# A change to a kernel

A Trainium2 kernel in raw Bass. Each change is traced through the code before it is run; then its result is given, and at the end why.

## The inputs

From the reference program:

~~~python
D_MODEL = 1024
BATCH = 1
SEQ = 256
DEPTH = 1
HEAD_DIM = 64
H_SB = 6
H_MOBA = 5
H_DSA = 5
W_SB = H_SB * HEAD_DIM
W_MOBA = H_MOBA * HEAD_DIM
W_DSA = H_DSA * HEAD_DIM
MOBA_BLOCK = 256
MOBA_TOPK = 3
MOBA_Q_CHUNK = 64
DSA_TOPK_MAX = 256
IDX_HEADS = 8
IDX_DIM = 64
Q_BLOCK = 128
D_FF = -(-8 * D_MODEL // (3 * 256)) * 256
N_BRANCH = 3
D_IN = 3 * W_SB + 3 * W_MOBA + 3 * W_DSA + IDX_HEADS * IDX_DIM + IDX_DIM + IDX_HEADS + N_BRANCH * D_MODEL
RMS_EPS = 1e-6
NEG_BIG = -1e30
ALIBI_HEADS = H_MOBA + H_DSA
kernel_name = "hybrid_sb_moba_dsa_adaln_sandwich"
_drawn_inputs = setup_inputs
def setup_inputs(seed: int = 0) -> dict:
    key = jax.random.key(seed)
    ks = jax.random.split(key, 16)
    nrm = lambda k, shape, s: jax.random.normal(k, shape, jnp.float32) * s
    L, D = DEPTH, D_MODEL
    return {
        "x": nrm(ks[0], (BATCH, SEQ, D), 1.0),
        "c": nrm(ks[1], (BATCH, D), 1.0),
        "w_ada": nrm(ks[2], (L, D, 6 * D), 0.5 * D ** -0.5),
        "b_ada": nrm(ks[3], (L, 6 * D), 0.01),
        "g_pre_mix": 1.0 + nrm(ks[4], (L, D), 0.02),
        "g_post_mix": 1.0 + nrm(ks[5], (L, D), 0.02),
        "w_in": nrm(ks[6], (L, D, D_IN), D ** -0.5),
        "b_gate": nrm(ks[7], (L, N_BRANCH * D), 0.01),
        "w_proj_sb": nrm(ks[8], (L, W_SB, D), W_SB ** -0.5),
        "w_proj_moba": nrm(ks[9], (L, W_MOBA, D), W_MOBA ** -0.5),
        "w_proj_dsa": nrm(ks[10], (L, W_DSA, D), W_DSA ** -0.5),
        "w_o": nrm(ks[11], (L, D, D), D ** -0.5),
        "g_pre_ffn": 1.0 + nrm(ks[12], (L, D), 0.02),
        "g_post_ffn": 1.0 + nrm(ks[13], (L, D), 0.02),
        "w_up": nrm(ks[14], (L, D, 2 * D_FF), D ** -0.5),
        "w_down": nrm(ks[15], (L, D_FF, D), D_FF ** -0.5),
    }
def setup_inputs(seed=0):
    import zlib
    import numpy as np
    out = dict(_drawn_inputs(seed))
    spreads = {}
    factors = {'b_ada': 2.875,
     'g_pre_mix': 2.873,
     'g_post_mix': 8.0,
     'b_gate': 21.505,
     'g_pre_ffn': 22.579,
     'g_post_ffn': 33.176}
    for name, (base, spread) in spreads.items():
        noise = np.random.default_rng([zlib.crc32(name.encode()), seed]).standard_normal(out[name].shape)
        drawn = base * np.exp(spread * noise) if base else spread * noise
        out[name] = __import__('jax').numpy.asarray(drawn.astype(out[name].dtype))
    for name, factor in factors.items():
        out[name] = (out[name] * factor).astype(out[name].dtype)
    return out
~~~

## The kernel

This version passes the check below. Parts that the changes do not touch are left out, as marked.

~~~python
from contextlib import ExitStack
import concourse.bass as bass
from concourse import mybir
F32 = mybir.dt.float32
F32R = mybir.dt.float32r
ALU = mybir.AluOpType
ACT = mybir.ActivationFunctionType
AX_X = mybir.AxisListType.X
P = 128
D = 1024
KC = D // P
S = 256
TT = S // P
HD = 64
H_SB, H_MB, H_DS, H_IX = 6, 5, 5, 8
W_SB, W_MB, W_DS, W_IX = H_SB * HD, H_MB * HD, H_DS * HD, H_IX * HD
FF = 2816
TOPK = min(256, S // 4)
EPS = 1e-6
SCALE = HD ** -0.5
# ... lines 21 to 23 left out
SLOPES = [2.0 ** (-8.0 * (i + 1) / (H_MB + H_DS)) for i in range(H_MB + H_DS)]
CAUSAL = 3 * P
BANK = 512
# ... lines 27 to 29 left out
T_QIX, T_KIX, T_QMB, T_KMB, T_QSB, T_KSB, T_QDS, T_KDS = 0, 4, 5, 8, 11, 14, 17, 20
# ... lines 31 to 42 left out
FSTEP = 2 * P
N_FFN = FF // FSTEP
# ... lines 45 to 56 left out
def mix_units():
    units = []
# ... lines 59 to 90 left out
def y_done(t, n):
    return PROJ_DONE[-1] + 3 * t + 2 + n
O_CHUNK = {"mb": [3, 3, 4, 4, 7], "sb": [0, 0, 1, 1, 2, 2], "ds": [5, 5, 6, 6, 8]}
N_OCH = 9
FULL_OCH = 7
BRANCH_CHUNKS = {"sb": [0, 1, 2], "mb": [3, 4, 7], "ds": [5, 6, 8]}
HEADS = [("mb", h, T_QMB, T_KMB, V_MB) for h in range(H_MB)]
HEADS += [("sb", h, T_QSB, T_KSB, V_SB) for h in range(H_SB)]
HEADS += [("ds", h, T_QDS, T_KDS, V_DS) for h in range(H_DS)]
N_HEADS = len(HEADS)
HEAD_START = 14
HEAD_EVERY = 2
SCORES_AT = {HEAD_START + HEAD_EVERY * n: n for n in range(N_HEADS)}
EXP_AT = {u + 1: n for u, n in SCORES_AT.items()}
NORM_AT = {u + 2: n for u, n in SCORES_AT.items()}
# ... lines 106 to 118 left out
SOFT_NO = {n: i for i, n in enumerate(n for n in range(N_HEADS) if HEADS[n][0] != "sb")}
SB_FIRST = H_MB
SB_NO = {n: i for i, n in enumerate(n for n in range(N_HEADS) if HEADS[n][0] == "sb")}
def z_place(n):
    branch, h = HEADS[n][0:2]
    if branch == "mb":
        return 2 + n % 2
    if branch == "sb":
        return 2 + h % 4
    return (5, 4, 2, 3, 2)[h]
# ... lines 129 to 158 left out
VEC_GATE, VEC_ADA, VEC_PRE_MIX, VEC_POST_MIX, VEC_PRE_FFN, VEC_POST_FFN, VEC_END = (
# ... lines 160 to 175 left out
def decoder_layer(nc, x, c, w_ada, b_ada, g_pre_mix, g_post_mix, w_in, b_gate, w_proj_sb,
                  w_proj_moba, w_proj_dsa, w_o, g_pre_ffn, g_post_ffn, w_up, w_down, out):
    ctx = ExitStack()
    with ctx:
        def sb(name, shape, dt=F32, scope=ctx):
            return scope.enter_context(nc.sbuf_tensor(name, shape, dt))
        def sem(name):
            return ctx.enter_context(nc.semaphore(name))
        raw = [sb(f"raw{i}", [P, KC * BANK]) for i in range(2)]
        whi = [sb(f"whi{i}", [P, KC * BANK], F32R) for i in range(2)]
        wlo = [sb(f"wlo{i}", [P, KC * BANK], F32R) for i in range(2)]
        xt = sb("xt", [P, TT, D])
        hcut = sb("hcut", [P, KC, 2, S], F32R)
        hhi, hlo = hcut[:, :, 0, :], hcut[:, :, 1, :]
# ... lines 190 to 196 stand in the diff
        ccol = sb("ccol", [P, KC])
        csil_all = sb("csil", [P, KC + 1])
        csil = csil_all[:, 0:KC]
        pick = sb("pick", [P, 2])
# ... lines 201 to 207 stand in the diff
        qscale = sb("qscale", [P, 6])
        mix = ExitStack()
        v = sb("v", [P, TT, D], scope=mix)
        qk = sb("qk", [P, 3 * KC, S], scope=mix)
        gates = qk
        ohi = sb("ohi", [P, N_OCH, S], F32R, scope=mix)
        olo = sb("olo", [P, FULL_OCH, S], F32R, scope=mix)
        acc = sb("acc", [P, 2 * D], scope=mix)
# ... lines 216 to 222 stand in the diff
        work = sb("work", [P, CAUSAL], scope=mix)
        wixt = work[0:HD + H_IX, 0:S]
        wix = sb("wix", [P, TT, H_IX], scope=mix)
        vecs = sb("vecs", [P, VEC_END], scope=mix)
        top8 = sb("top8", [P, TT, 8], scope=mix)
        bufa = [sb(f"bufa{i}", [P, CAUSAL], scope=mix) for i in range(2)]
        bufp = [sb(f"bufp{i}", [P, CAUSAL], scope=mix) for i in range(2)]
        buft = [sb(f"buft{i}", [P, CAUSAL], scope=mix) for i in range(2)]
        squares0 = [acc[:, D * t:D * (t + 1)] for t in range(TT)]
        htmp, rootrow = [b[:, 0:S] for b in bufp], buft[0][:, 0:S]
        smax = sb("smax", [P, 2, TT], scope=mix)
        ssum = sb("ssum", [P, 2, TT], scope=mix)
        mix.close()
        early = ExitStack()
        sb("early_pad", [P, (TT + 3 * KC // 4 + N_OCH // 4) * D + (N_OCH % 4 + FULL_OCH) * S], scope=early)
        wo_early = sb("wo_early", [P, 2, D], F32R, scope=early)
# ... lines 239 to 248 stand in the diff
        start.close()
        ffn = ExitStack()
        gb = [None] + [sb(f"gb{g}", [P, D], scope=ffn) for g in (1, 2)]
        draw = [sb(f"draw{i}", [P, 2, D], scope=ffn) for i in range(2)]
        dhi = [sb(f"dhi{i}", [P, 2, D], F32R, scope=ffn) for i in range(2)]
        dlo = [sb(f"dlo{i}", [P, 2, D], F32R, scope=ffn) for i in range(2)]
        fsil = [sb(f"fsil{i}", [P, 2, S], scope=ffn) for i in range(2)]
        usum = sb("usum", [P, 2, S], scope=ffn)
        fhi = [sb(f"fhi{i}", [P, 2, S], F32R, scope=ffn) for i in range(2)]
        flo = [sb(f"flo{i}", [P, 2, S], F32R, scope=ffn) for i in range(2)]
        ffn.close()
        psum = ctx.enter_context(nc.psum_tensor("psum", [P, 8, BANK], F32))
        bank = [psum[:, i, :] for i in range(8)]
        B_UNIT, B_Z, B_T, B_O, B_ADA = 0, 2, 4, 6, 7
        B_Y = ((6, 0), (4, 6))
        B_TURNED = (2, 4)
        B_UP = ((2, 3), (0, 1))
# ... lines 266 to 277 left out
        x_in, c_in, stored = [sem(f"x_in{t}") for t in range(TT)], sem("c_in"), sem("stored")
        consts, qscale_set = sem("consts"), sem("qscale_set")
        w_hi, w_lo = sem("w_hi"), sem("w_lo")
        units = sem("units")
# ... lines 282 to 288 left out
        ss_ready, var_ready, sqrt_ready, xn_ready = sem("ss_ready"), sem("var_ready"), sem("sqrt_ready"), sem("xn_ready")
        x_turned, h_act, h_dve, h_hi, h_lo = sem("x_turned"), sem("h_act"), sem("h_dve"), sem("h_hi"), sem("h_lo")
        wix_turned, wix_ready, dve_scaled = sem("wix_turned"), sem("wix_ready"), sem("dve_scaled")
        col_ready = sem("col_ready")
        ones_set, gate_in, gate_bias_in, gate_done, gate_hi, gate_lo, gate_ready = (
            sem("ones_set"), sem("gate_in"), sem("gate_bias_in"), sem("gate_done"), sem("gate_hi"), sem("gate_lo"), sem("gate_ready"))
        gain_turned, grow_ready = sem("gain_turned"), sem("grow_ready")
        gain_out, gain_in = [None, sem("gain_out1"), sem("gain_out2")], [None, sem("gain_in1"), sem("gain_in2")]
        vec_in, vec_turned, vec_ready = sem("vec_in"), sem("vec_turned"), sem("vec_ready")
        logits, relu_ready, score_added, score_masked = (sem("logits"), sem("relu_ready"), sem("score_added"),
# ... lines 299 to 310 stand in the diff
        gate_summed, u_summed = sem("gate_summed"), sem("u_summed")
        block = ctx.enter_context(nc.Block())
        x_dram = x.rearrange("b (t p) d -> p (b t) d", p=P)
# ... lines 314 to 371 left out
        def _(sp):
# ... lines 373 to 392 left out
            def load(b):
                dst, arrived = raw[b % 2], raw_in[b % 2]
# ... lines 395 to 435 left out
            for i in range(2):
# ... lines 437 to 439 left out
                if i == 0:
                    sp.wait_ge(units, BLOCK_DONE[B_WO - 1])
# ... lines 442 to 457 left out
            with sp.Fori(3, N_FFN - 1, 2) as i:
                load_step(i, 1)
                load_step(i + 1, 0)
            for t in range(TT):
                for n in range(2):
                    cols = slice(BANK * n, BANK * (n + 1))
                    sp.wait_ge(x_new, 4 + 2 * t + n + 1)
                    sp.dma_start(out_dram[:, t, cols], xt[:, t, cols]).then_inc(stored, 16)
            sp.wait_ge(stored, 16 * 2 * TT)
        @block.gpsimd
        def _(pool):
            pool.memset(ident[:, :], 0.0).then_inc(consts, 1)
# ... lines 470 to 484 stand in the diff
            def load_part(n):
                g, k, a = ADA_PARTS[n]
                if n < 2:
# ... lines 488 to 491 left out
                c0 = D * (2 * g + a)
                pool.dma_start(ada_part[n % 2], ada_dram[:, k, c0:c0 + D]).then_inc(part_in[n % 2], 16)
# ... lines 494 to 496 left out
            def load_gain(g):
                pool.wait_ge(gain_out[g], 16)
                pool.dma_start(gb[g][:, :], gain_dram[g:g + 1, :].to_broadcast([P, D])).then_inc(gain_in[g], 16)
            load_part(0)
            load_part(1)
            for u in range(FIRST_UNIT, N_UNITS):
                if u == max(LOGIT_PAIR_AT):
                    pool.wait_ge(score_added, TT * H_IX)
# ... lines 505 to 507 left out
                if u in SECOND_AT and SECOND_AT[u] in SB_NO:
                    i = SB_NO[SECOND_AT[u]]
                    n = SECOND_AT[u]
                    pool.wait_ge(a_ready, i + 1)
# ... lines 512 to 538 left out
        def _(act):
            steps = [0]
            def then(ins):
                steps[0] += 1
                ins.then_inc(act_step, 1)
                act.wait_ge(act_step, steps[0])
            def cut_hi(b, q):
                if q == 0:
# ... lines 547 to 549 left out
                    else:
                        act.wait_ge(units, hold(b))
                p, chunks, cols = block_parts(b)[q]
                act.activation(block_view(whi[b % 2], b)[0:p, chunks, cols], block_view(raw[b % 2], b)[0:p, chunks, cols],
                               ACT.Copy).then_inc(w_hi, 1)
            def cut_wo_hi(k):
                act.wait_ge(wo_in[k], 16)
                if k == 3:
                    act.wait_ge(units, hold(B_PROJ))
                elif k == 7:
                    act.wait_ge(m_turned, 2)
                elif k < 4:
                    act.wait_ge(units, hold(B_WO))
                elif k == 6:
                    act.wait_ge(units, hold(B_WO + 1))
                act.activation(wo_hi(k), wo_raw(k), ACT.Copy).then_inc(wo_hi_done, 1)
            def square_sum(j, n, src, squares):
                act.activation(squares, src, ACT.Square, accum_out=ssq[:, j, n:n + 1]).then_inc(ss_ready, 1)
            def root(j):
                act.wait_ge(var_ready, j + 1)
                act.activation(root_[:, j:j + 1], var[:, j:j + 1], ACT.Sqrt).then_inc(sqrt_ready, 1)
            def load_roots():
                act.activation(warm[:, :], csil[:, 0:1], ACT.Sqrt, scale=0.0, bias=1.0)
            def modulate(t):
                act.wait_ge(x_turned, 2 * t + 1)
                act.wait_ge(col_ready, 3)
                for c in range(4):
                    act.activation(hx[:, t, c, :], bank[B_TURNED[t]][:, P * c:P * (c + 1)], ACT.Identity,
                                   bias=col[1][:, 8 + c:9 + c], scale=col[2][:, c:c + 1]).then_inc(h_act, 1)
            def cut_h(t):
                tokens = slice(P * t, P * (t + 1))
                for half, ready in enumerate((h_act, h_dve)):
                    act.wait_ge(ready, 4 * (t + 1))
                    act.activation(hhi[:, 4 * half:4 * half + 4, tokens], hx[:, t, 4 * half:4 * half + 4, :],
                                   ACT.Copy).then_inc(h_hi, 1)
            def keep_gain(g):
                act.wait_ge(gain_turned, g)
                act.activation(grow[g][:, :], bank[B_ADA][0:KC, 0:P], ACT.Copy).then_inc(grow_ready, 1)
            def take_unit(u):
                b, what, c0, n, dest = UNITS[u]
                src = first_place(u) if u < FIRST_UNIT else bank[B_UNIT + u % 2]
                act.wait_ge(units, 2 * (u // 2) + 2 if u < FIRST_UNIT else u + 1)
# ... lines 592 to 595 left out
                elif what == "features":
                    scale = SCALE if T_QSB <= dest < T_KSB else 1.0
                    if T_QMB <= dest < T_KMB:
                        scale = qscale[0:n, dest - T_QMB:dest - T_QMB + 1]
                    elif T_QDS <= dest < T_KDS:
                        scale = qscale[0:n, 3 + dest - T_QDS:4 + dest - T_QDS]
                    ins = act.activation(qk[0:n, dest, :], src[0:n, 0:S], ACT.Copy, scale=scale)
                elif what == "two heads":
                    for part, (tile, p0) in enumerate(dest):
                        scale = SCALE / SLOPES[8] if tile == T_QMB + 2 else 1.0
                        ins = act.activation(qk[p0:p0 + HD, tile, :], src[HD * part:HD * (part + 1), 0:S], ACT.Copy, scale=scale)
                elif what == "last head":
                    for part in range(2):
                        scale = SCALE / SLOPES[9] if dest[part] == T_QDS + 2 else 1.0
# ... lines 610 to 634 left out
            def keep_row(g, c0, c1):
# ... lines 636 to 638 left out
                act.activation(mrow[:, P * c0:P * c1], bank[5][:, P * c0:P * c1], ACT.Copy).then_inc(row_kept, 1)
            def chunk_cut_hi(k, front):
                act.wait_ge((front_in if front else back_in)[k], 16)
                cols = front_cols(front)
                act.activation(chunk_view(whi, end_hi, k)[:, cols], chunk_view(raw, None, k)[:, cols], ACT.Copy).then_inc(w_hi, 1)
            def chunk_h_hi(k):
                act.wait_ge(mod_cols, columns_made(k))
                act.wait_ge(x_scaled, k + 1)
                act.activation(hhi[:, k, :], h32[:, k, :], ACT.Identity, bias=col[0][:, k:k + 1],
                               scale=col[0][:, KC + k:KC + k + 1]).then_inc(chunk_hi, 1)
            for k in range(KC):
# ... lines 650 to 660 left out
                else:
                    act.wait_ge(front_in[k], 16)
                    act.wait_ge(back_in[k], 16)
# ... lines 664 to 671 stand in the diff
                cut_hi(FIRST_BLOCK, q)
            for u in range(FIRST_UNIT):
                take_unit(u)
            for u in range(FIRST_UNIT, N_UNITS):
# ... lines 676 to 679 left out
                if u in EXP_AT and EXP_AT[u] in SB_NO:
                    n = EXP_AT[u]
                    act.wait_ge(z_ready, n + 1)
                    if SB_NO[n] == 0:
                        act.wait_ge(p_turned, softs_before(n))
# ... lines 685 to 695 stand in the diff
                        if h >= 2:
                            act.wait_ge(score_added, TT * (h - 1))
                        act.activation(bufp[h % 2][:, :], bank[B_Z + h % 4][:, 0:CAUSAL], ACT.Relu).then_inc(relu_ready, 1)
                if u in EXP_AT and EXP_AT[u] in SOFT_NO:
                    n = EXP_AT[u]
                    branch, h = HEADS[n][0:2]
                    act.wait_ge(max_ready, SOFT_NO[n] + 1)
                    if n >= 2:
                        if n - 2 in SB_NO:
                            act.wait_ge(sums, SB_NO[n - 2] + 1)
                        else:
                            act.wait_ge(p_turned, SOFT_NO[n - 2] + 1)
                    for t, (c0, c1) in enumerate(((0, P), (P, CAUSAL))):
                        ins = act.activation(bufp[n % 2][:, c0:c1], bufa[n % 2][:, c0:c1], ACT.Exp,
                                             scale=SLOPES[2 * h + (branch == "ds")],
                                             bias=smax[:, n % 2, t:t + 1], accum_out=ssum[:, n % 2, t:t + 1])
                    ins.then_inc(exp_ready, 1)
                if u in OUTPUT_AT:
# ... lines 714 to 716 left out
                    act.activation(ohi[0:parts, ch, :], bank[B_O][0:parts, 0:S], ACT.Copy).then_inc(o_hi, len(heads))
                if u in SECOND_AT:
# ... lines 719 to 721 left out
                    if n in SB_NO:
                        act.wait_ge(sums, SB_NO[n] + 1)
# ... lines 724 to 749 left out
            def second_up_hi(q):
                if q == 0:
                    act.wait_ge(raw_in[0], RAW_COUNT[0] + 32)
                    act.wait_ge(units, BLOCK_DONE[B_WO])
                act.activation(block_view(whi[1], B_FFN)[:, 2 * q:2 * q + 2, :],
                               block_view(raw[0], B_FFN)[:, 2 * q:2 * q + 2, :], ACT.Copy).then_inc(up_hi, 1)
            def cut_up_hi(i, part, q):
# ... lines 757 to 759 left out
                act.activation(block_view(whi[part], B_FFN)[:, 2 * q:2 * q + 2, :],
                               block_view(raw[part], B_FFN)[:, 2 * q:2 * q + 2, :], ACT.Copy).then_inc(up_hi, 1)
            def cut_down_hi(i, slot, first=False):
                act.wait_ge(down_in[slot], 8 * (i + 1 + slot))
                if not first:
                    act.wait_ge(down_done, i - 1)
                act.activation(dhi[slot][:, :, :], draw[slot][:, :, :], ACT.Copy).then_inc(d_hi, 1)
            def norm_y(k, t):
                j = 2 + 2 * t if k == 0 else 6 + t
                for n in range(2):
                    if k == 0:
                        act.wait_ge(units, y_done(t, n))
                    else:
                        act.wait_ge(down_done, N_FFN - 2 + 2 * t + n + 1)
# ... lines 774 to 777 left out
                root(j)
            def norm_new_x(t):
                for n in range(2):
# ... lines 781 to 793 stand in the diff
                cut_h(t)
            def silu_tile(i, slot, j, whole):
                if whole:
# ... lines 797 to 802 left out
            def f_part(i, slot, j):
                act.wait_ge(f_ready, 2 * i + j + 1)
                act.activation(fhi[slot][:, j, :], fsil[slot][:, j, :], ACT.Copy).then_inc(f_hi, 1)
# ... lines 806 to 825 left out
            act.wait_ge(up_done, 4 * (N_FFN - 1))
            act.wait_ge(gate_done, KC + 1)
            act.activation(whi[1][:, 0:D], gsum, ACT.Copy).then_inc(gate_hi, 1)
# ... lines 829 to 834 left out
        def _(dve):
            steps = [0]
            def then(ins):
                steps[0] += 1
                ins.then_inc(dve_step, 1)
                dve.wait_ge(dve_step, steps[0])
            def cut_lo(b, q):
# ... lines 842 to 846 left out
                        dve.memset(block_view(wlo[b % 2], b)[HD:P, chunks, cols].bitcast(F32), 0.0)
                dve.tensor_tensor(block_view(wlo[b % 2], b)[0:p, chunks, cols], block_view(raw[b % 2], b)[0:p, chunks, cols],
                                  block_view(whi[b % 2], b)[0:p, chunks, cols].bitcast(F32), ALU.subtract).then_inc(w_lo, 1)
# ... lines 850 to 869 stand in the diff
                    dve.tensor_scalar(hx[:, t, c, :], bank[B_TURNED[t] + 1][:, P * (c - 4):P * (c - 3)], col[2][:, c:c + 1],
                                      col[1][:, 8 + c:9 + c], ALU.mult, ALU.add).then_inc(h_dve, 1)
            def cut_h(t):
                tokens = slice(P * t, P * (t + 1))
                for half in range(2):
                    dve.wait_ge(h_hi, 2 * t + half + 1)
                    dve.tensor_tensor(hlo[:, 4 * half:4 * half + 4, tokens], hx[:, t, 4 * half:4 * half + 4, :],
                                      hhi[:, 4 * half:4 * half + 4, tokens].bitcast(F32), ALU.subtract).then_inc(h_lo, 1)
            def columns(g):
# ... lines 879 to 882 left out
                then(dve.tensor_tensor(m.rearrange("p (j c) -> p j c", j=4), vecs[:, bias:bias + 2 * KC].rearrange("p (j c) -> p j c", j=4),
                                       turned_sums, ALU.subtract))
                if g == 1:
                    ins = dve.tensor_tensor(first, first, vecs[:, VEC_POST_MIX:VEC_POST_MIX + KC], ALU.mult)
                else:
                    ins = dve.scalar_tensor_tensor(first, first, 1.0, vecs[:, VEC_PRE_FFN:VEC_PRE_FFN + KC], ALU.add, ALU.mult)
                then(ins)
                dve.sem_inc(col_ready, 1)
            def accumulate(n):
                g, k, a = ADA_PARTS[n]
                sums, part = acc[:, D * a:D * (a + 1)], ada_part[n % 2]
# ... lines 894 to 900 left out
                else:
                    ins = dve.scalar_tensor_tensor(sums, part, csil[:, k:k + 1], sums, ALU.mult, ALU.add)
# ... lines 903 to 953 left out
            def first_columns(k):
                dve.wait_ge(mod_first, portion_of(k) + 1)
                sums, base = mod_columns(True, 1), VEC_ADA + KC + k
# ... lines 957 to 959 left out
            def other_columns(c0, c1):
                dve.wait_ge(mod_turned, portion_of(c0) + 1)
                n, sums = c1 - c0, mod_columns(False, c1 - c0)
                scale, base = col[0][:, KC + c0:KC + c1], VEC_ADA + KC + c0
# ... lines 964 to 996 left out
            for u in range(FIRST_UNIT, N_UNITS):
# ... lines 998 to 1001 left out
                if u == FIRST_UNIT:
                    dve.wait_ge(wix_turned, 1)
                    then(dve.tensor_copy(wix[:, :, :], bank[B_ADA][:, 0:TT * H_IX].rearrange("p (t h) -> p t h", t=TT)))
                    dve.sem_inc(wix_ready, 1)
                if u in LOGIT_PAIR_AT:
                    for h in (2 * LOGIT_PAIR_AT[u], 2 * LOGIT_PAIR_AT[u] + 1):
                        dve.wait_ge(relu_ready, h + 1)
                        if h:
                            dve.wait_ge(score_added, TT * h)
                        for t, (c0, c1) in enumerate(((0, P), (P, CAUSAL))):
                            w = wix[:, t, h:h + 1]
                            if h == 0:
                                ins = dve.tensor_scalar(score[:, c0:c1], bufp[0][:, c0:c1], w, 0.0, ALU.mult, ALU.add)
                            else:
                                ins = dve.scalar_tensor_tensor(score[:, c0:c1], bufp[h % 2][:, c0:c1], w, score[:, c0:c1],
                                                               ALU.mult, ALU.add)
                            ins.then_inc(score_added, 1)
                if u in OUTPUT_AT:
# ... lines 1020 to 1022 left out
                    lo = olo[0:parts, ch, :] if ch < FULL_OCH else ohi[HD:P, ch, :]
                    dve.tensor_tensor(lo, bank[B_O][0:parts, 0:S], ohi[0:parts, ch, :].bitcast(F32),
                                      ALU.subtract).then_inc(o_lo, len(heads))
                if u in NORM_AT and NORM_AT[u] in SOFT_NO:
                    n = NORM_AT[u]
                    i = SOFT_NO[n]
                    dve.wait_ge(exp_ready, i + 1)
                    then(dve.reciprocal(ssum[:, n % 2, :], ssum[:, n % 2, :]))
# ... lines 1031 to 1036 stand in the diff
                    i = SB_NO[n]
                    dve.wait_ge(ln_ready, i + 1)
                    if n >= 2:
                        if n - 2 in SB_NO:
                            dve.wait_ge(sums, SB_NO[n - 2] + 1)
                        else:
                            dve.wait_ge(p_turned, SOFT_NO[n - 2] + 1)
                    dve.scalar_tensor_tensor(bufp[n % 2][:, :], z, 0.0, bufa[n % 2][:, :], ALU.max, ALU.add).then_inc(sp_ready, 1)
                if u in SCORES_AT and SCORES_AT[u] in SOFT_NO:
                    n = SCORES_AT[u]
                    branch, h = HEADS[n][0:2]
                    z = bank[z_place(n)][:, 0:CAUSAL]
# ... lines 1049 to 1056 stand in the diff
                    then(ins)
                    dve.tensor_scalar(smax[:, n % 2, :], smax[:, n % 2, :], -slope, None, ALU.mult).then_inc(max_ready, 1)
                if u in ROUND_AT:
                    r = ROUND_AT[u]
# ... lines 1061 to 1063 left out
                    halves = ((0, 0, P), (1, P, CAUSAL))
                    for t, c0, c1 in halves:
                        ins = dve.max(top8[:, t, :], src[:, c0:c1])
                    then(ins)
                    for t, c0, c1 in halves:
                        ins = dve.match_replace(work[:, c0:c1], top8[:, t, :], src[:, c0:c1], TAKEN)
                    then(ins)
# ... lines 1071 to 1077 stand in the diff
                if u in SUM_AT:
                    rows(SUM_AT[u])
                if u in COLUMNS_AT:
                    columns(COLUMNS_AT[u])
            def gate_tile(f):
# ... lines 1083 to 1085 left out
                dve.wait_ge(units, N_UNITS + f + 1)
                if f >= 2:
                    dve.wait_ge(merged, f - 1)
                dve.tensor_tensor(prod[f % 2][:, :, :], branches(f).rearrange("p (b s) -> p b s", b=3),
                                  gates[:, :, :].rearrange("p (b f) s -> p f b s", b=3)[:, f], ALU.mult).then_inc(gated, 1)
            def merge_two(f):
                dve.wait_ge(gated, f + 1)
                dve.tensor_tensor(prod[f % 2][:, 0, :], prod[f % 2][:, 0, :], prod[f % 2][:, 1, :], ALU.add).then_inc(two_merged, 1)
            def merge_third(f):
                dve.wait_ge(two_merged, f + 1)
                dve.tensor_tensor(h32[:, f, :], prod[f % 2][:, 0, :], prod[f % 2][:, 2, :], ALU.add).then_inc(merged, 1)
            def merge_lo(f):
                dve.wait_ge(m_hi, f + 1)
                dve.tensor_tensor(hlo[:, f, :], h32[:, f, :], hhi[:, f, :].bitcast(F32), ALU.subtract).then_inc(m_lo, 1)
            p, chunks, cols = block_parts(B_PROJ + 1)[3]
            dve.wait_ge(units, N_UNITS)
# ... lines 1102 to 1125 left out
            def second_up_lo(q):
                dve.wait_ge(up_hi, q + 1)
                dve.tensor_tensor(block_view(wlo[1], B_FFN)[:, 2 * q:2 * q + 2, :], block_view(raw[0], B_FFN)[:, 2 * q:2 * q + 2, :],
                                  block_view(whi[1], B_FFN)[:, 2 * q:2 * q + 2, :].bitcast(F32), ALU.subtract).then_inc(up_lo, 1)
            def add_residual(k, t):
# ... lines 1131 to 1137 stand in the diff
                    dve.wait_ge(gain_in[1], 16)
                gain(0)
# ... lines 1140 to 1146 stand in the diff
                                             ALU.mult, ALU.add).then_inc(x_new, 1)
            def cut_up_lo(i, part, q):
                dve.wait_ge(up_hi, 4 * (i - 1) + q + 1)
                dve.tensor_tensor(block_view(wlo[part], B_FFN)[:, 2 * q:2 * q + 2, :], block_view(raw[part], B_FFN)[:, 2 * q:2 * q + 2, :],
                                  block_view(whi[part], B_FFN)[:, 2 * q:2 * q + 2, :].bitcast(F32), ALU.subtract).then_inc(up_lo, 1)
            def cut_down_lo(i, slot):
                dve.wait_ge(d_hi, i + 1)
                dve.tensor_tensor(dlo[slot][:, :, :], draw[slot][:, :, :], dhi[slot][:, :, :].bitcast(F32), ALU.subtract).then_inc(d_lo, 1)
# ... lines 1155 to 1161 stand in the diff
            for t in range(TT):
                cut_h(t)
            def halves_sum(dst, src):
                return dve.tensor_reduce(dst, src.rearrange("p (a s) -> p s a", a=2), AX_X, ALU.add)
# ... lines 1166 to 1170 left out
            def f_tile(i, slot, j, whole=False):
                if whole:
                    dve.wait_ge(silu_done, j + 1)
                    dve.tensor_tensor(fsil[slot][:, j, :], bank[j][:, S:2 * S], fsil[slot][:, j, :], ALU.mult).then_inc(f_ready, 1)
# ... lines 1175 to 1179 left out
                dve.tensor_tensor(fsil[slot][:, j, :], usum[:, j, :], fsil[slot][:, j, :], ALU.mult).then_inc(f_ready, 1)
            def f_rest(i, slot, j):
                dve.wait_ge(f_hi, 2 * i + j + 1)
                dve.tensor_tensor(flo[slot][:, j, :], fsil[slot][:, j, :], fhi[slot][:, j, :].bitcast(F32), ALU.subtract).then_inc(f_lo, 1)
            def gate_part_sum(i):
# ... lines 1185 to 1187 left out
                dve.scalar_tensor_tensor(gsum, gpart, csil_all[:, bass.ds(i - 1, 1)], gsum, ALU.mult, ALU.add).then_inc(gate_done, 1)
# ... lines 1189 to 1225 left out
        def _(pe):
# ... lines 1227 to 1278 left out
            def sum_acc(g):
# ... lines 1280 to 1284 left out
                for j in range(PART_COLS[g] // BANK):
                    mm = pe.matmul(bank[B_ADA][32 * j:32 * j + 32, :], neg1[:, 0:32], acc[:, BANK * j:BANK * (j + 1)],
                                   start=True, stop=True, tile_position=(0, 32 * j))
                mm.then_inc(summed, 1)
            def turn_rows(g):
                pe.wait_ge(m_ready, g)
                for n in range(4):
                    mm = pe.transpose(bank[B_ADA][:, P * n:P * (n + 1)], mrow[:, P * n:P * (n + 1)], ident[:, :])
                mm.then_inc(m_turned, 1)
            def turn_gain(g):
# ... lines 1295 to 1305 stand in the diff
                if u < FIRST_UNIT + 2:
                    pe.wait_ge(unit_read, 2 * (u - FIRST_UNIT + 1))
                else:
# ... lines 1309 to 1321 left out
                mm.then_inc(units, 1)
            def query_major(heads, done):
                for dst, q, k, p0 in heads:
                    pe.matmul(dst[:, 0:P], q[p0:p0 + HD, 0:P], k[p0:p0 + HD, 0:P], start=True, stop=True)
                for dst, q, k, p0 in heads:
                    pe.matmul(dst[:, P:CAUSAL], q[p0:p0 + HD, P:S], k[p0:p0 + HD, :], start=True, stop=True).then_inc(done, 1)
            def key_major(heads, done):
                for dst, q, k, p0 in heads:
                    pe.matmul(dst[:, 0:S], k[p0:p0 + HD, 0:P], q[p0:p0 + HD, :], start=True, stop=False, skip_group_check=True)
                for dst, q, k, p0 in heads:
                    pe.matmul(dst[:, S:CAUSAL], k[p0:p0 + HD, P:S], q[p0:p0 + HD, P:S], start=False, stop=True,
                              skip_group_check=True).then_inc(done, 1)
            def scores(together):
                for n in together:
# ... lines 1336 to 1338 left out
                    elif m in SB_NO:
                        pe.wait_ge(a_ready, SB_NO[m] + 1)
                    else:
                        pe.wait_ge(max_ready, SOFT_NO[m] + 1)
                    if z_place(n) == B_T:
                        pe.wait_ge(pt_ready, softs_before(SB_FIRST))
                made = []
                for n in together:
                    _, h, tq, tk, _ = HEADS[n]
                    made.append((bank[z_place(n)], qk[:, tq + h // 2, :], qk[:, tk + h // 2, :], HD * (h % 2)))
                (key_major if together[0] in SB_NO else query_major)(made, z_ready)
# ... lines 1350 to 1359 stand in the diff
                    if i >= 1:
                        pe.wait_ge(pt_ready, i)
                    for m in range(n + 2):
                        if m < N_HEADS and z_place(m) == B_T and HEADS[m][0] == "ds":
                            pe.wait_ge(max_ready, SOFT_NO[m] + 1)
                    for c in range(3):
                        mm = pe.transpose(bank[B_T][:, P * c:P * (c + 1)], bufp[n % 2][:, P * c:P * (c + 1)], ident[:, :])
                    mm.then_inc(p_turned, 1)
            def output(heads):
                for n in heads:
                    if n in SB_NO:
                        pe.wait_ge(a_masked, 2 * (SB_NO[n] + 1))
                    else:
                        pe.wait_ge(pt_ready, SOFT_NO[n] + 1)
                if heads[0]:
                    pe.wait_ge(o_lo, heads[0])
                for keys in range(2):
                    for n in heads:
                        h, v0 = HEADS[n][1], HEADS[n][4]
                        p0, a = HD * (h % 2), buft[n % 2]
                        dst, cols = bank[B_O][p0:p0 + HD, :], slice(v0 + HD * h, v0 + HD * (h + 1))
                        if keys == 0:
                            pe.matmul(dst[:, 0:S], v[:, 0, cols], a[:, 0:S], start=True, stop=False, skip_group_check=True)
                        else:
                            pe.matmul(dst[:, P:S], v[:, 1, cols], a[:, S:CAUSAL], start=False, stop=True,
                                      skip_group_check=True).then_inc(o_ready, 1)
# ... lines 1386 to 1482 left out
            for f in range(KC):
# ... lines 1484 to 1493 left out
                for i, branch in enumerate(("sb", "mb", "ds")):
                    dst = branches(f)[:, S * i:S * (i + 1)]
# ... lines 1496 to 1510 left out
            for t in range(TT):
# ... lines 1512 to 1519 left out
                for n in range(2):
# ... lines 1521 to 1524 left out
                    mm.then_inc(units, 1)
                    if t == 1 and n == 0:
                        turn_x(0)
            def first_product(t, j, a, k, first, last):
                w = block_view(raw[1], B_FFN)
                return pe.matmul(bank[j][:, S * a + P * t:S * a + P * (t + 1)], w[:, k, FSTEP * a + P * j:FSTEP * a + P * (j + 1)],
                                 hx[:, t, k, :], start=first, stop=last, skip_group_check=True)
# ... lines 1532 to 1543 left out
                    for j in range(2):
                        for a in range(2):
                            mm = first_product(1, j, a, k, n == 0 and a == 0, n == KC - 1)
                mm.then_inc(up_done, 4)
# ... lines 1548 to 1553 stand in the diff
            def up(i, slot, first):
                if not first:
                    pe.wait_ge(up_hi, 4 * i)
                    pe.wait_ge(up_lo, 4 * i)
                for j in range(2):
# ... lines 1559 to 1562 left out
                    for a in range(2):
# ... lines 1564 to 1568 left out
                        dst = bank[B_UP[j][a]]
# ... lines 1570 to 1641 left out
~~~

## The check

Each version is built for the chip and then run in the instruction-level simulator with its race detector on. The run must end, and the outputs must be finite and agree with the reference within bounds. A version can fail by a data race, a semaphore race, a deadlock, NaN or inf, wrong values, a read of memory that it has not written, or a refusal by the build. The simulator fills memory that was never written with NaN and refuses most reads of bytes that still belong to an earlier tile. The race detector takes semaphore waits and drains, with what follows from them, as order. Queue order serves between TensorE's matmuls and transposes, except in the row-tile case below; on another engine it does not order a compute instruction's write after an earlier compute instruction's read, whatever the distance. It also counts as data races, when nothing orders them, two engines on one PSUM bank and 32-partition quadrant, reads included; two matmuls from different row tiles of one tiling mode into one bank and quadrant; and two Pool instructions in which different Q7 cores both read or both write the same 16 partitions, the cores being counted from each operand's start partition. A wait on an engine's compute instruction covers its earlier compute instructions. Most reads of SBUF or PSUM bytes last written under another tensor's name are refused, padding included.

## Change 1, to the kernel above

~~~diff
--- before.py
+++ after.py
@@ -190,7 +190,6 @@
         xn = sb("xn", [P, TT, D])
         hx = xn[:, :, :].rearrange("p t (k n) -> p t k n", n=P)
         ada_part = [xn[:, t, :] for t in range(TT)]
-        diag = [xn[:, t, D - P:D] for t in range(TT)]
         gpart, gsum = [xn[:, t, :] for t in range(TT)]
         h32 = xn[:, :, :].rearrange("p t (k n) -> p (t k) n", n=S)
         ident = sb("ident", [P, P])
@@ -201,7 +200,7 @@
         crep = sb("crep", [P, KC, 32])
         col = [sb(f"col{g}", [P, 16]) for g in range(3)]
         ssq = sb("ssq", [P, 8, 2])
-        var, root_, rinv = (sb(name, [P, 8]) for name in ("var", "root", "rinv"))
+        var, minus_half, root_, rinv = (sb(name, [P, 8]) for name in ("var", "minus_half", "root", "rinv"))
         warm = sb("warm", [P, 1])
         grow = [None, sb("grow1", [KC, P])]
         ones = sb("ones", [P, P], F32R)
@@ -216,7 +215,8 @@
         mrow = sb("mrow", [P, BANK], scope=mix)
         dist = sb("dist", [P, CAUSAL], scope=mix)
         dsel = sb("dsel", [P, CAUSAL], scope=mix)
-        tri = sb("tri", [P, P], scope=mix)
+        tri = sb("tri", [P, P], F32R, scope=mix)
+        neg_all = sb("neg_all", [P, P], F32R, scope=mix)
         neg1 = sb("neg1", [P, P], scope=mix)
         vec_rows = sb("vec_rows", [VEC_END, P], scope=mix)
         score = sb("score", [P, CAUSAL], scope=mix)
@@ -239,10 +239,15 @@
         wo_last = sb("wo_last", [P, 2, D], F32R, scope=early)
         early.close()
         gated_part = ExitStack()
-        sb("prod_pad", [P, TT * D + (3 * KC + N_OCH + FULL_OCH) * S + 2 * D + BANK + 4 * CAUSAL + 3 * P + 2 * TT * 8 + VEC_END],
+        sb("prod_pad", [P, TT * D + (3 * KC + N_OCH + FULL_OCH) * S + 2 * D + BANK + 4 * CAUSAL + 4 * P + 2 * TT * 8 + VEC_END],
            scope=gated_part)
         prod = [sb(f"prod{i}", [P, 3, S], scope=gated_part) for i in range(2)]
         gated_part.close()
+        cut_part = ExitStack()
+        sb("cut_pad", [P, TT * D + (3 * KC + N_OCH + FULL_OCH) * S + 2 * D + BANK + 4 * CAUSAL + 4 * P + 2 * TT * 8 + VEC_END],
+           scope=cut_part)
+        sp_cut = [[sb(f"sp_{name}{i}", [P, CAUSAL], F32R, scope=cut_part) for i in range(2)] for name in ("hi", "lo")]
+        cut_part.close()
         start = ExitStack()
         ada = sb("ada", [P, KC, 2, ADA_COLS], scope=start)
         end_hi, end_lo = [[sb(f"end_{name}{i}", [P, CHUNK_COLS], F32R, scope=start) for i in range(2)] for name in ("hi", "lo")]
@@ -299,12 +304,12 @@
                                                         sem("score_masked"))
         z_ready, max_ready, exp_ready, p_ready = sem("z_ready"), sem("max_ready"), sem("exp_ready"), sem("p_ready")
         p_turned, pt_ready = sem("p_turned"), sem("pt_ready")
-        ln_ready, sp_ready, sp_masked, sums, a_ready, a_masked = (sem("ln_ready"), sem("sp_ready"), sem("sp_masked"),
+        ln_ready, sp_ready, sp_masked, sp_hi, sp_lo, sums, a_ready, a_masked = (sem("ln_ready"), sem("sp_ready"), sem("sp_masked"), sem("sp_hi"), sem("sp_lo"),
                                                                  sem("sums"), sem("a_ready"), sem("a_masked"))
         o_ready, o_hi, o_lo = sem("o_ready"), sem("o_hi"), sem("o_lo")
         sig_ready, gated, merged, m_hi, m_lo = sem("sig_ready"), sem("gated"), sem("merged"), sem("m_hi"), sem("m_lo")
         two_merged, wo_hi_done, wo_lo_done = sem("two_merged"), sem("wo_hi_done"), sem("wo_lo_done")
-        x_new = sem("x_new")
+        x_new, rinv_ready, xn_other = sem("x_new"), sem("rinv_ready"), sem("xn_other")
         up_done, down_done, silu_done, f_ready, f_hi, f_lo = (sem("up_done"), sem("down_done"), sem("silu_done"),
                                                              sem("f_ready"), sem("f_hi"), sem("f_lo"))
         d_hi, d_lo, up_hi, up_lo = sem("d_hi"), sem("d_lo"), sem("up_hi"), sem("up_lo")
@@ -470,15 +475,14 @@
             pool.wait_ge(consts, 1)
             pool.affine_select(out=ident[:, :], in_=ident[:, :], compare_op=ALU.not_equal, fill=1.0,
                                base=0, pattern=[[-1, P]], channel_multiplier=1).then_inc(ident_ready, 1)
-            pool.memset(tri[:, :], -1.0).then_inc(consts, 1)
             pool.memset(neg1[:, :], -1.0).then_inc(consts, 1)
             pool.iota(bufa[0][:, 0:P].bitcast(mybir.dt.int32), pattern=[[1, P]], base=0, channel_multiplier=-1).then_inc(consts, 1)
             pool.iota(bufa[0][:, P:CAUSAL].bitcast(mybir.dt.int32), pattern=[[1, 2 * P]], base=-P, channel_multiplier=-1).then_inc(consts, 1)
-            pool.wait_ge(consts, 5)
-            pool.affine_select(out=tri[:, :], in_=tri[:, :], compare_op=ALU.is_ge, fill=0.0,
+            pool.wait_ge(consts, 4)
+            pool.affine_select(out=tri[:, :], in_=neg1[:, :], compare_op=ALU.is_ge, fill=0.0,
                                base=0, pattern=[[-1, P]], channel_multiplier=1).then_inc(consts, 1)
             pool.tensor_copy(dist[:, :], bufa[0][:, :].bitcast(mybir.dt.int32)).then_inc(consts, 1)
-            pool.wait_ge(consts, 7)
+            pool.wait_ge(consts, 6)
             for c0 in (0, 2 * P):
                 pool.affine_select(out=dist[:, c0:c0 + P], in_=dist[:, c0:c0 + P], compare_op=ALU.is_ge, fill=MASKED,
                                    base=0, pattern=[[-1, P]], channel_multiplier=1).then_inc(consts, 1)
@@ -664,8 +668,9 @@
                     act.activation(chunk_view(whi, end_hi, k), chunk_view(raw, None, k), ACT.Copy).then_inc(w_hi, 2)
                     chunk_h_hi(k)
                 if k == 2:
-                    act.wait_ge(consts, 3)
+                    act.wait_ge(consts, 2)
                     act.activation(ones[:, :], neg1[:, :], ACT.Copy, scale=-1.0).then_inc(ones_set, 1)
+                    act.activation(neg_all[:, :], neg1[:, :], ACT.Copy).then_inc(ones_set, 1)
                 if k == KC - 1:
                     act.preload_act_table_set("natural_log_exp_and_others")
             for q in range(4):
@@ -685,11 +690,15 @@
                     z = bank[z_place(n)][:, 0:CAUSAL]
                     e = bufa[n % 2][:, :]
                     if n >= 2:
-                        act.wait_ge(sp_ready if n - 2 in SB_NO else p_ready, (SB_NO[n - 2] + 1) if n - 2 in SB_NO else SOFT_NO[n - 2] + 1)
+                        act.wait_ge(sums if n - 2 in SB_NO else p_ready, (SB_NO[n - 2] + 1) if n - 2 in SB_NO else SOFT_NO[n - 2] + 1)
                     then(act.activation(e, z, ACT.Abs))
                     then(act.activation(e, e, ACT.Exp, scale=-1.0))
                     act.activation(e, e, ACT.Ln, bias=1.0).then_inc(ln_ready, 1)
                 take_unit(u)
+                if u in NORM_AT and NORM_AT[u] in SB_NO:
+                    n = NORM_AT[u]
+                    act.wait_ge(sp_masked, 2 * (SB_NO[n] + 1))
+                    act.activation(sp_cut[0][n % 2][:, :], bufp[n % 2][:, :], ACT.Copy).then_inc(sp_hi, 1)
                 if u in LOGIT_PAIR_AT:
                     for h in (2 * LOGIT_PAIR_AT[u], 2 * LOGIT_PAIR_AT[u] + 1):
                         act.wait_ge(logits, h + 1)
@@ -781,13 +790,19 @@
                     act.wait_ge(x_new, 2 * t + n + 1)
                     square_sum(3 + 2 * t, n, xt[:, t, BANK * n:BANK * (n + 1)], squares[n])
                 root(3 + 2 * t)
+            def scale_new_x(t):
+                j = 3 + 2 * t
+                act.wait_ge(rinv_ready, t + 1)
+                act.activation(xn[:, t, BANK:D], xt[:, t, BANK:D], ACT.Copy, scale=rinv[:, j:j + 1]).then_inc(xn_other, 1)
             squares = [f[:, :, :].rearrange("p j n -> p (j n)") for f in flo]
             norm_y(0, 0)
             norm_new_x(0)
+            scale_new_x(0)
             second_up_hi(0)
             norm_y(0, 1)
             norm_new_x(1)
             second_up_hi(2)
+            scale_new_x(1)
             second_up_hi(3)
             modulate(1)
             for t in range(TT):
@@ -850,20 +865,21 @@
             def cut_wo_lo(k):
                 dve.wait_ge(wo_hi_done, WO_RANK[k])
                 dve.tensor_tensor(wo_lo(k), wo_raw(k), wo_hi(k).bitcast(F32), ALU.subtract).then_inc(wo_lo_done, 1)
-            def inverse_root(j, meanwhile=lambda: None):
-                v, r, t = var[:, j:j + 1], rinv[:, j:j + 1], root_[:, j:j + 1]
+            def inverse_root(j):
+                v, half, r, t = [a[:, j:j + 1] for a in (var, minus_half, rinv, root_)]
                 dve.wait_ge(ss_ready, 2 * j + 1)
                 then(dve.tensor_scalar(v, ssq[:, j, 0:1], 1.0 / D, EPS, ALU.mult, ALU.add))
                 dve.wait_ge(ss_ready, 2 * j + 2)
-                dve.scalar_tensor_tensor(v, ssq[:, j, 1:2], 1.0 / D, v, ALU.mult, ALU.add).then_inc(var_ready, 1)
-                meanwhile()
+                then(dve.scalar_tensor_tensor(v, ssq[:, j, 1:2], 1.0 / D, v, ALU.mult, ALU.add))
+                dve.sem_inc(var_ready, 1)
+                then(dve.tensor_scalar(half, v, -0.5, None, ALU.mult))
                 dve.wait_ge(sqrt_ready, j + 1)
                 then(dve.reciprocal(r, t))
-                then(dve.tensor_scalar(t, v, r, r, ALU.mult, ALU.mult))
-                then(dve.tensor_scalar(t, t, -0.5, 1.5, ALU.mult, ALU.add))
-                then(dve.tensor_scalar(r, r, t, None, ALU.mult))
-            def spread_root(j, t):
-                dve.tensor_scalar(diag[t], ident[:, :], rinv[:, j:j + 1], None, ALU.mult).then_inc(xn_ready, 1)
+                then(dve.tensor_scalar(t, half, r, r, ALU.mult, ALU.mult))
+                then(dve.tensor_scalar(r, t, 1.5, r, ALU.add, ALU.mult))
+            def scale_new_x(j, t):
+                dve.sem_inc(rinv_ready, 1)
+                dve.tensor_scalar(xn[:, t, 0:BANK], xt[:, t, 0:BANK], rinv[:, j:j + 1], None, ALU.mult).then_inc(xn_ready, 1)
             def modulate(t):
                 dve.wait_ge(x_turned, 2 * t + 2)
                 for c in range(4, 8):
@@ -1031,6 +1047,11 @@
                     for t, (c0, c1) in enumerate(((0, P), (P, CAUSAL))):
                         ins = dve.tensor_scalar(bufp[n % 2][:, c0:c1], bufp[n % 2][:, c0:c1], ssum[:, n % 2, t:t + 1], None, ALU.mult)
                     ins.then_inc(p_ready, 1)
+                if u in NORM_AT and NORM_AT[u] in SB_NO:
+                    n = NORM_AT[u]
+                    dve.wait_ge(sp_hi, SB_NO[n] + 1)
+                    dve.tensor_tensor(sp_cut[1][n % 2][:, :], bufp[n % 2][:, :], sp_cut[0][n % 2][:, :].bitcast(F32),
+                                      ALU.subtract).then_inc(sp_lo, 1)
                 if u in EXP_AT and EXP_AT[u] in SB_NO:
                     n = EXP_AT[u]
                     z = bank[z_place(n)][:, 0:CAUSAL]
@@ -1049,8 +1070,10 @@
                     i = SOFT_NO[n]
                     slope = SLOPES[2 * h + (branch == "ds")]
                     dve.wait_ge(z_ready, n + 1)
+                    if n - 2 in SB_NO:
+                        dve.wait_ge(sums, SB_NO[n - 2] + 1)
                     if n == 0:
-                        dve.wait_ge(consts, 9)
+                        dve.wait_ge(consts, 8)
                     for t, (c0, c1) in enumerate(((0, P), (P, CAUSAL))):
                         ins = dve.tensor_tensor_reduce(bufa[n % 2][:, c0:c1], z[:, c0:c1], reach(n)[:, c0:c1], 1.0, LOWEST,
                                                        ALU.add, ALU.max, smax[:, n % 2, t:t + 1])
@@ -1071,7 +1094,7 @@
                     if r == TOPK_ROUNDS - 1:
                         then(dve.tensor_tensor(work[:, :], work[:, :], score[:, :], ALU.not_equal))
                         then(dve.tensor_scalar(work[:, :], work[:, :], -MASKED, MASKED, ALU.mult, ALU.add))
-                        dve.wait_ge(consts, 9)
+                        dve.wait_ge(consts, 8)
                         then(dve.tensor_tensor(dsel[:, :], work[:, :], dist[:, :], ALU.add))
                 for n in ADA_AT.get(u, ()):
                     accumulate(n)
@@ -1131,7 +1154,10 @@
                 j = 2 + 2 * t if k == 0 else 6 + t
                 halves = [slice(BANK * n, BANK * (n + 1)) for n in range(2)]
                 def gain(n):
-                    dve.wait_ge(ss_ready, 2 * j + n + 1)
+                    if k == 0:
+                        dve.wait_ge(units, y_done(t, n))
+                    else:
+                        dve.wait_ge(down_done, N_FFN - 2 + 2 * t + n + 1)
                     ins = dve.tensor_tensor(xn[:, t, halves[n]], bank[B_Y[k][t] + n][:, :], gb[k + 1][:, halves[n]], ALU.mult)
                     ins.then_inc(dve_scaled, 1)
                 if t == 0 and k == 0:
@@ -1140,7 +1166,8 @@
                 if k == 0 and t == 1:
                     modulate(0)
                     second_up_lo(1)
-                inverse_root(j, lambda: gain(1))
+                gain(1)
+                inverse_root(j)
                 for n in range(2):
                     dve.wait_ge(dve_scaled, 2 * (2 * k + t) + n + 1)
                     dve.scalar_tensor_tensor(xt[:, t, halves[n]], xn[:, t, halves[n]], rinv[:, j:j + 1], xt[:, t, halves[n]],
@@ -1155,7 +1182,7 @@
             for t in range(TT):
                 add_residual(0, t)
                 inverse_root(3 + 2 * t)
-                spread_root(3 + 2 * t, t)
+                scale_new_x(3 + 2 * t, t)
                 for q in ((0,), (2, 3))[t]:
                     second_up_lo(q)
             modulate(TT - 1)
@@ -1295,11 +1322,11 @@
                 pe.wait_ge(col_ready, g + 1)
                 pe.transpose(bank[B_ADA][0:KC, 0:P], col[g][:, GAIN_COLUMNS[g]], ident[:, :]).then_inc(gain_turned, 1)
             def turn_x(t):
-                pe.wait_ge(xn_ready, t + 1)
-                for half in range(2):
+                for half, ready in enumerate((xn_ready, xn_other)):
+                    pe.wait_ge(ready, t + 1)
                     for c in range(4 * half, 4 * half + 4):
                         dst = bank[B_TURNED[t] + half][:, P * (c % 4):P * (c % 4 + 1)]
-                        mm = pe.matmul(dst, xt[:, t, P * c:P * (c + 1)], diag[t], start=True, stop=True)
+                        mm = pe.transpose(dst, xn[:, t, P * c:P * (c + 1)], ident[:, :])
                     mm.then_inc(x_turned, 1)
             def unit(u):
                 b, what, c0, n, dest = UNITS[u]
@@ -1350,10 +1377,14 @@
             def second(n):
                 if n in SB_NO:
                     i = SB_NO[n]
-                    pe.wait_ge(sp_masked, 2 * (i + 1))
-                    z, s = bank[z_place(n)], bufp[n % 2]
-                    pe.matmul(z[:, 0:CAUSAL], tri[:, :], s[:, :], start=False, stop=False, skip_group_check=True)
-                    pe.matmul(z[:, P:S], neg1[:, :], s[:, S:CAUSAL], start=False, stop=True, skip_group_check=True).then_inc(sums, 1)
+                    pe.wait_ge(sp_lo, i + 1)
+                    if i == 0:
+                        pe.wait_ge(ones_set, 2)
+                    z = bank[z_place(n)]
+                    for s in (sp_cut[0][n % 2], sp_cut[1][n % 2]):
+                        pe.matmul(z[:, 0:CAUSAL], tri[:, :], s[:, :], start=False, stop=False, skip_group_check=True)
+                        mm = pe.matmul(z[:, P:S], neg_all[:, :], s[:, S:CAUSAL], start=False, stop=True, skip_group_check=True)
+                    mm.then_inc(sums, 1)
                 else:
                     i = SOFT_NO[n]
                     pe.wait_ge(p_ready, i + 1)
@@ -1548,6 +1579,7 @@
             pe.wait_ge(raw_in[1], RAW_COUNT[1] + 32)
             for j in range(2):
                 pe.wait_ge(dve_scaled, 3 + j)
+                pe.wait_ge(ss_ready, 9 + j)
                 first_up_0(j)
             turn_x(1)
             first_up_1()
~~~

### Trace

1. Hunks, in order.
- `diag` (a view of `xn`) goes; `minus_half` [P,8] comes; `tri` becomes F32R; `neg_all` [P,P] F32R joins the `mix` scope.
- `prod_pad` grows by P; a new `cut_part` scope holds `sp_cut` hi and lo, two each of [P,384] F32R.
- New semaphores: `sp_hi`, `sp_lo`, `rinv_ready`, `xn_other`.
- Pool: the `tri` memset goes, `tri` is selected from `neg1`, and the `consts` counts fall by one.
- ACT: `neg_all` copy; bufa reuse waits on `sums`; `sp_hi` cut; `scale_new_x`.
- DVE: `inverse_root` rewritten; `spread_root` becomes `scale_new_x`; `sp_lo` cut; a `sums` wait before soft bufa writes; `consts` 8; `gain` waits on `units` or `down_done` instead of `ss_ready`, and `gain(1)` moves ahead of `inverse_root`.
- PE: `turn_x` transposes `xn`; `second` makes four F32R matmuls; `first_up_0` gets a wait on `ss_ready`.

2. Space, in bytes per partition. The shared tensors: raw, whi and wlo 98304; xt 8192, hcut 16384, xn 8192; the small ones from `ident` to `qscale` about 3136 with padding. That is 134208. The `mix` scope: v 8192, qk 24576, ohi 9216, olo 7168, acc 8192, mrow 2048, dist and dsel 3072, tri, neg_all, neg1 and vec_rows 2048, score and work 3072, wix, vecs and top8 about 544 (VEC_END taken as 104), six buffers 9216, smax and ssum 64, together 77408. The sum is 211616 against about 208 KiB = 212992. It fits, narrowly.

3. Where does `sp_cut` lie? `cut_pad` is 2048+10240+2048+512+1536+512+32+104 = 17032 floats = 68128 bytes, exactly the offset of `bufa[0]`. So hi0 and hi1 lie on bufa[0] and bufa[1], and lo0 and lo1 on bufp[0] and bufp[1]. Does that destroy live data? For SB head n, Ln in bufa is read by the DVE op that signals `sp_ready`; ACT writes hi only after `sp_masked, 2 * (SB_NO[n] + 1)`. The printed code does not show the masking lines, but masking needs `sp_ready`. The lo cut reads bufp and hi and writes bufp's bytes element by element, after `sp_hi`. Nothing reads bufp by that name until it is rewritten.

4. Reuse two heads later: n=7 (ACT) waits `sums` ≥ 1 for n=5 before Abs writes bufa[1]; n=5 waits `p_ready` for head 3. DVE soft heads 11 and 12 wait `sums` 5 and 6 before writing bufa. DVE's bufp write and ACT's soft Exp already wait on `sums`. PE's reads of hi and lo end before `sums`. Closed by `mm.then_inc(sums, 1)` on the last matmul.

5. Could the new cut deadlock? Head 5: scores at unit 24, Exp at 25, cut at 26. ACT takes unit 26, then waits `sp_masked`; DVE waits `sp_hi` in unit 26; PE's `second` waits `sp_lo`. The table `SECOND_AT` and PE's order within a unit are left out. ACT's wait at unit 25 for `p_turned` of all five early soft heads, the last normalised at 24, indicates that `second` is issued no later than unit 25 for head 4. No cycle is visible in the printed lines.

6. Constants: ident memset 1, neg1 2, iotas 3 and 4, tri 5, dist copy 6, two selects 8. The waits 4, 6, 8 and ACT's 2 match. `tri` is written as F32R by Pool, `neg_all` by ACT before `ones_set` 2, which PE awaits at i=0. `tri` reaches PE through DVE's `consts, 8` and the `max_ready` chain. All four matmuls keep start=False on a bank that `key_major` opened, so they add.

7. Root arithmetic: half = -0.5v, t = half·r², r = (t+1.5)·r, the same Newton step as before. Each small result is awaited by `then`. `var_ready` is raised by `sem_inc` after `then` has waited, so ACT reads a finished `var`.

8. `turn_x`: DVE scales `xn[:, t, 0:512]` and ACT `xn[:, t, 512:1024]` after `rinv_ready`. DVE's earlier reads of that `xn` half ended with `x_new`, which ACT awaited in `norm_new_x`. PE waits for each half separately, and `modulate` overwrites `hx` only after the matching `x_turned`. Closed by `pe.wait_ge(ready, t + 1)`.

9. `gain`. Before: `dve.wait_ge(ss_ready, 2 * j + n + 1)`, then a DVE read of `bank[B_Y[k][t] + n]`. Now for k=0 it is `dve.wait_ge(units, y_done(t, n))`. ACT's `norm_y` has `act.wait_ge(units, y_done(t, n))`, with the same threshold, followed by the square sum for slot j (lines 774 to 777 are left out). Does ACT read the same bank? `square_sum` is what raises `ss_ready`, slot j=2+2t holds the sum of squares of the y product, and that product lies in the bank for which both engines await `units`. The added `pe.wait_ge(ss_ready, 9 + j)` before `first_up_0(j)` agrees: 9 and 10 are slot j=4, so PE now needs ACT's own reads of banks 0 and 1 covered before it rewrites them.

10. Can something else order the two reads? Trip k=0, t=0: `B_Y[0][0]` is 6. Once y_done(0,0) is reached, ACT squares bank 6, all 128 partitions, and DVE multiplies bank 6 into `xn`. DVE has one more wait, `gain_in[1]`, on a DMA of the gain row, which does not wait on this square sum in the printed lines. `gain(1)` does the same on bank 7 and now precedes `inverse_root`, whose `dve.wait_ge(ss_ready, 2 * j + 1)` comes too late. In the other direction, ACT cannot be waiting for this `dve_scaled`: in the passing code DVE's `gain` waited for ACT's `ss_ready`, so such a wait would have been a cycle, and the diff adds none.

11. The other trips: t=1 uses banks 0 and 1 with y_done(1, n) on both engines. For k=1, j=6+t, both engines wait `down_done, N_FFN - 2 + 2 * t + n + 1` and then use banks 4, 5 and 6, 7. The pattern repeats four times, with two halves each.

12. Are two reads harmless? The Trainium skill's PSUM page says that ScalarE and VectorE reading one bank in the same 32-partition quadrant at once raises `PSUM_COLLISION`, reads against reads included. The check counts this pair as a data race too. PE's new `ss_ready` wait protects only the later overwrite, not the pair of reads.

13. Weighing: the buffer aliases, counts, space and Newton step hold on the printed lines. The removed `ss_ready` wait leaves ACT's square and DVE's gain on one bank with nothing between them on any schedule, first at bank 6 for t=0. The forecast is a data race by PSUM bank conflict; the remaining doubt is in the hidden source operand of `norm_y`.

Verdict before the run: it fails with a data race (chance of passing: 6 in 100).

### Result

The version failed with a data race.

~~~text
PsumBankConflict: PSUM bank conflict (core 0): Activation READ(psum) and the earlier DVE READ(psum) both use PSUM bank 6, partitions 0-31, and nothing orders them: the earlier instruction is DVE instruction #366 and engine Activation is only synchronized with DVE instructions through #365.
Prior Instruction I-1856 : DVE TensorTensor wait:S[units]>=61 out=[dt.float32@xn_set:[[2048, 128], [1, 512]]] in=[dt.float32@psum_set+3072:[[4096, 128], [1, 512]], dt.float32@gb1_set:[[1024, 128], [1, 512]]] op=AluOpType.mult  update:S[dve_scaled]++1
Current Instruction I-960 : ACT Activation wait:S[units]>=61 out=[dt.float32r@flo0_set:[[512, 128], [1, 512]], dt.float32@ssq_set+4:[[16, 128], [1, 1]]] in=[dt.float32@psum_set+3072:[[4096, 128], [1, 512]], 0, 1, 0] func=ActivationFunctionType.Square  update:S[ss_ready]++1
~~~

## Trying a fix

Steps 9 and 10 found this: DVE #366 is `gain(0)` and the Activation is `norm_y`'s square, both released by `units` 61 on bank 6. `gain` must await each half's `ss_ready`, as before the change; that one line serves all eight trips, including those of step 11.

~~~diff
--- before.py
+++ after.py
@@ -1155,8 +1155,5 @@
                 halves = [slice(BANK * n, BANK * (n + 1)) for n in range(2)]
                 def gain(n):
-                    if k == 0:
-                        dve.wait_ge(units, y_done(t, n))
-                    else:
-                        dve.wait_ge(down_done, N_FFN - 2 + 2 * t + n + 1)
+                    dve.wait_ge(ss_ready, 2 * j + n + 1)
                     ins = dve.tensor_tensor(xn[:, t, halves[n]], bank[B_Y[k][t] + n][:, :], gb[k + 1][:, halves[n]], ALU.mult)
                     ins.then_inc(dve_scaled, 1)
~~~

Each gain now follows the square of its own half, and that square follows the matmul, so no bank is read by two engines at once. `gain(1)` before `inverse_root` adds no cycle: DVE already awaited both squares there before `var_ready`. PE's `ss_ready` waits become redundant. The remaining risk is a later fault around `scale_new_x`, `turn_x` or the precision, which the first stop hid; the printed waits order those accesses. Chance of passing: 88 in 100.

The patched version passed the check.

The pass confirms that the restored `ss_ready` wait orders each gain after its square; the patched version was not run on a chip. It cures the fault and gives up only the early release of `gain` by `units` and `down_done`. `gain(1)` stays ahead of `inverse_root`. `pe.wait_ge(ss_ready, 9 + j)` is left in and now redundant, since `dve_scaled` implies it.

## Why change 1 failed

The rule is in the check's text and on the Trainium skill's PSUM page: two engines may not be on one bank and 32-partition quadrant together, reads included. In the starting kernel DVE's wait on `ss_ready` put its read after ACT's. A chip would be exposed too: the page reports `PSUM_COLLISION` and mostly wrong data for overlapping ScalarE and VectorE reads. That overlap was not run here.

The trace in hindsight. Steps 9, 10 and 12 decided it, and they hold.

Step 9 rested on the left-out source operand of `norm_y`; the message settles it. Step 5's place for `second` and step 3's masking order rested on left-out lines, and step 2 took VEC_END as 104. The patched version keeps the `sp_cut` aliases and the four F32R matmuls, so its pass answers those doubts for the checker. The message names only the first pair. On the printed lines the second half of k=0, t=0, the first half of k=0, t=1 and the k=1 pairs lack the same order. At k=0, t=1 the second `gain` follows `second_up_lo(1)`, whose `up_hi` wait likely depends on a left-out ACT line, so step 11 is open for that half.

To carry over. When a wait on another engine's completion is replaced by a wait on the producer, check whether the old wait also kept two engines' accesses to one PSUM bank and quadrant apart, because they conflict there even when both only read.
